# A change to a kernel

A Trainium2 kernel in raw Bass. Each change is traced through the code before it is run; then its result is given, and at the end why.

## The inputs

From the reference program:

~~~python
D_MODEL = 1024
BATCH = 1
SEQ = 2048
DEPTH = 1
CTX_LEN = 256
GRID_W = 64
F32 = jnp.float32
EPS = 1e-6
N_MOD = 6
D_MIX = D_MODEL
D_LRU = D_MIX // 2
LRU_BLOCKS = 8
LRU_BLOCK_DIM = D_LRU // LRU_BLOCKS
CONV_W = 4
LRU_C = 8.0
D_RET = D_MIX - D_LRU
RET_HEADS = 4
RET_HEAD_DIM = D_RET // RET_HEADS
RET_CHUNK = 128
ROPE_BASE = 10000.0
N_EXPERTS = 64
TOP_K = 6
N_GROUPS = 8
TOP_GROUPS = 4
D_EXPERT = D_MODEL // 4
D_SHARED = D_EXPERT
ROUTE_SCALE = 2.5
MOE_BLOCK = 128
kernel_name = "hybrid_lru_retention_moe_dit_block"
_drawn_inputs = setup_inputs
def setup_inputs(seed: int = 0) -> dict:
    key = jax.random.key(seed)
    ks = jax.random.split(key, 28)
    def nrm(k, shape, scale):
        return jax.random.normal(k, shape, F32) * scale
    u = jax.random.uniform(ks[15], (DEPTH, 2, D_LRU), F32, minval=0.9, maxval=0.999)
    s = u ** (1.0 / LRU_C)
    return {
        'x': nrm(ks[0], (BATCH, SEQ, D_MODEL), 1.0),
        'c': nrm(ks[1], (BATCH, D_MODEL), 1.0),
        'ctx': nrm(ks[2], (BATCH, CTX_LEN, D_MODEL), 1.0),
        'c_ctx': nrm(ks[3], (D_MODEL,), 1.0),
        'w_mod': nrm(ks[4], (DEPTH, D_MODEL, N_MOD * D_MODEL), D_MODEL ** -0.5),
        'b_mod': nrm(ks[5], (DEPTH, N_MOD * D_MODEL), 0.01),
        'norm_mix': 1.0 + nrm(ks[6], (DEPTH, D_MODEL), 0.01),
        'norm_ffn': 1.0 + nrm(ks[7], (DEPTH, D_MODEL), 0.01),
        'w_in': nrm(ks[8], (DEPTH, D_MODEL, 2 * D_LRU + 4 * D_RET), D_MODEL ** -0.5),
        'conv_w': nrm(ks[9], (DEPTH, CONV_W, D_LRU), CONV_W ** -0.5),
        'conv_b': nrm(ks[10], (DEPTH, D_LRU), 0.01),
        'lru_w_rec': nrm(ks[11], (DEPTH, 2, LRU_BLOCKS, LRU_BLOCK_DIM, LRU_BLOCK_DIM), LRU_BLOCK_DIM ** -0.5),
        'lru_b_rec': nrm(ks[12], (DEPTH, 2, D_LRU), 0.01),
        'lru_w_in': nrm(ks[13], (DEPTH, 2, LRU_BLOCKS, LRU_BLOCK_DIM, LRU_BLOCK_DIM), LRU_BLOCK_DIM ** -0.5),
        'lru_b_in': nrm(ks[14], (DEPTH, 2, D_LRU), 0.01),
        'lru_lambda': jnp.log(s) - jnp.log1p(-s),
        'w_out': nrm(ks[16], (DEPTH, D_MIX, D_MODEL), D_MIX ** -0.5),
        'w_router': nrm(ks[17], (DEPTH, D_MODEL, N_EXPERTS), D_MODEL ** -0.5),
        'b_router': nrm(ks[18], (DEPTH, N_EXPERTS), 0.01),
        'w_exp_gate': nrm(ks[19], (DEPTH, N_EXPERTS, D_MODEL, D_EXPERT), D_MODEL ** -0.5),
        'w_exp_up': nrm(ks[20], (DEPTH, N_EXPERTS, D_MODEL, D_EXPERT), D_MODEL ** -0.5),
        'w_exp_down': nrm(ks[21], (DEPTH, N_EXPERTS, D_EXPERT, D_MODEL), D_EXPERT ** -0.5),
        'w_sh_gate': nrm(ks[22], (DEPTH, D_MODEL, D_SHARED), D_MODEL ** -0.5),
        'w_sh_up': nrm(ks[23], (DEPTH, D_MODEL, D_SHARED), D_MODEL ** -0.5),
        'w_sh_down': nrm(ks[24], (DEPTH, D_SHARED, D_MODEL), D_SHARED ** -0.5),
        'norm_final': 1.0 + nrm(ks[25], (D_MODEL,), 0.01),
    }
def setup_inputs(seed=0):
    import zlib
    import numpy as np
    out = dict(_drawn_inputs(seed))
    spreads = {}
    factors = {'lru_b_rec': 6.16, 'lru_b_in': 4.414, 'norm_final': 5.312}
    for name, (base, spread) in spreads.items():
        noise = np.random.default_rng([zlib.crc32(name.encode()), seed]).standard_normal(out[name].shape)
        drawn = base * np.exp(spread * noise) if base else spread * noise
        out[name] = __import__('jax').numpy.asarray(drawn.astype(out[name].dtype))
    for name, factor in factors.items():
        out[name] = (out[name] * factor).astype(out[name].dtype)
    return out
~~~

## The kernel

This version passes the check below. Parts that the changes do not touch are left out, as marked.

~~~python
from contextlib import ExitStack
import numpy as np
import concourse.bass as bass
from concourse import mybir
F32 = mybir.dt.float32
F32R = mybir.dt.float32r
I32 = mybir.dt.int32
U32 = mybir.dt.uint32
ALU = mybir.AluOpType
ACT = mybir.ActivationFunctionType
AX = mybir.AxisListType
P = 128
D = 1024
KC = D // P
SEQ = 2048
CTX = 256
NT = SEQ // P
NC = CTX // P
# ... lines 19 to 25 left out
N_EXP = 64
# ... lines 27 to 29 left out
D_EXP = 256
EPS = 1e-6
ROUTE_SCALE = 2.5
NE = N_EXP + 1
LIST = SEQ
# ... lines 35 to 39 left out
class Count:
    def __init__(self, eng, sem, base=0):
        self.eng, self.sem, self.base, self.n = eng, sem, base, 0
    def of(self, instruction, next_apart=False):
        self.n += 1
        instruction.then_inc(self.sem, 1)
        self.eng.wait_ge(self.sem, self.base + self.n)
        if next_apart:
            self.eng.nop(nofuse=True)
# ... lines 49 to 51 left out
        eng.nop(nofuse=True)
# ... lines 53 to 69 left out
def passes():
    down = [NC + t for t in reversed(range(NT))]
    order = (down + [1, 0], [1, 0] + down, down[::-1], down)
# ... lines 73 to 89 left out
def front(nc, for_dma, io, mod_d, hx_d, xa_d, ga_d, kr_d, rec_d, yl_d, h2_d, sum_d, list_d, sf, ident):
    N_HEAD, N_REST = 4, 8
    HALF = KC // 2
# ... lines 93 to 96 left out
    before = [0] + [NCT + i * 2 * NCT for i in range(NG)]
# ... lines 98 to 102 left out
        first = sum(turns[i][:c])
        return range(first, first + turns[i][c]) if i + 1 < n_groups else range(0)
    def summed(i, c):
        first = 0 if i == 0 else (i - 1) * sum(sums) + sum(sums[:c])
# ... lines 107 to 140 left out
    with ExitStack() as ctx:
        def sb(name, shape, dt=F32, held_by=ctx):
            return held_by.enter_context(nc.sbuf_tensor(name, shape, dt))
        def sem(name):
            return ctx.enter_context(nc.semaphore(name))
        def dma_sem(name):
            return for_dma.enter_context(nc.semaphore(name))
# ... lines 148 to 151 left out
        with ExitStack() as first:
# ... lines 153 to 162 left out
            bcol = sb("b_mod_cols", [P, 2 * KC], held_by=first)
# ... lines 164 to 215 left out
        tanh_done, silu_own, silu_done, mm_done = sem("tanh_done"), sem("silu_own"), sem("silu_done"), sem("mm_done")
        row_done, col_done = sem("row_done"), sem("col_done")
        scale_own, scale_done, consts_set = sem("scale_own"), sem("scale_done"), sem("consts_set")
        sq_done, rstd_own, rstd_done, z_done, t_done = (sem(n) for n in "sq_done rstd_own rstd_done z_done t_done".split())
        wa_hi, wa_lo, h_done, hi_done, lo_done = (sem(n) for n in "wa_hi wa_lo h_done hi_done lo_done".split())
        p_done, xa_done, ga_done = sem("p_done"), sem("xa_done"), sem("ga_done")
        acc_done, sum_done, mod_copied, mod_turned, mod_done = (
            sem(n) for n in "acc_done modsum_done mod_copied mod_turned mod_done".split())
# ... lines 224 to 227 left out
        pads_set, fill_set, filled = sem("pads_set"), sem("fill_set"), dma_sem("filled")
# ... lines 229 to 237 left out
        rot_own, kr_done, kt_done, kt_copied = sem("rot_own"), sem("kr_done"), sem("kt_done"), sem("kt_copied")
        v_copied, vfb_done, kv_done, kvf_done = sem("v_copied"), sem("vfb_done"), sem("kv_done"), sem("kvf_done")
        sf_done, sbd_done, state_done, zeroed = sem("sf_done"), sem("sbd_done"), sem("state_done"), sem("sb_zeroed")
        qr_done, tg_done, sg_done = sem("qr_done"), sem("tg_done"), sem("sg_done")
        exp_lam, ch_own, ch_done, hb_done = sem("exp_lam"), sem("ch_own"), sem("ch_done"), sem("hb_done")
        u_own, u_done, gates_done, gt_done = sem("u_own"), sem("u_done"), sem("gates_done"), sem("gate_tanh_done")
        a_done, tl_done, a2_done, s2_done, beta_done = (sem(n) for n in "a_done tl_done a2_done s2_done beta_done".split())
        ib_done, b_done, scan_own, scan_done = sem("ib_done"), sem("b_done"), sem("scan_own"), sem("scan_done")
        hsum_done, y_done = sem("hsum_done"), sem("y_done")
# ... lines 247 to 273 left out
        def token(i):
            return first_tile[i] * P
        @block.sync
        def _(sp):
            sp.dma_start(cond[:], io["cond"]).then_inc(c_loaded, 16)
            def load_head(b):
                if b >= 4:
                    sp.wait_ge(mm_done, b - 3)
                sp.dma_start(head_raw(b)[0], io["w_mod_head"][b]).then_inc(wm_loaded[b], 16)
            def load_wa(m):
# ... lines 284 to 286 left out
                sp.dma_start(wa_raw[:, m % 2], io["w_a"][:, k, c]).then_inc(wa_loaded[m], 16)
            load_head(0)
            sp.dma_start(ident[:], io["ident"]).then_inc(i_loaded, 16)
            for b in range(1, 4):
                load_head(b)
            for dst, src in ((gain, "gain_mix"), (bcol, "b_mod_cols"), (brow, "b_mod_rows")):
                sp.dma_start(dst[:], io[src]).then_inc(m_loaded, 16)
# ... lines 294 to 300 left out
            def load_pass(p, m):
                sp.wait_ge(wa_lo, KC + p * HALF + m - 1)
                name, at = W_OF[p]
                sp.dma_start(wa_raw[:, m % 2], io[name][:, m * 2:m * 2 + 2, at:at + HD]).then_inc(wp_loaded[m % 2], 16)
            def load_rope(x):
                if x >= 2:
                    sp.wait_ge(*((kr_done, x - 1) if x < NT + 2 else (qr_done, x - NT - 1)))
                sp.dma_start(rope[:, x % 2], io["rope"][NT - 1 - x if x < NT else x - NT]).then_inc(rope_loaded[x % 2], 16)
            def load_kr(n):
                sp.dma_start(kri[:, n % 2], kr_d[S[FIRST[1] + n][2]]).then_inc(kri_loaded[n % 2], 16)
            def load_gates(c):
                sp.dma_start(wg[:].rearrange("p d g n -> p (d g n)"), io["lru_gates"][:, c * 4 * P:(c + 1) * 4 * P]).then_inc(g_loaded, 16)
# ... lines 313 to 324 left out
            for i, c in steps():
# ... lines 326 to 340 left out
                if i == n_groups - 1:
                    if c == 2:
                        sp.wait_ge(sum_done, N_REST)
                        for dst, src in ((small, "lru_small"), (zeta, "zeta"), (gc, "gc")):
                            sp.dma_start(dst[:], io[src]).then_inc(k_loaded, 16)
# ... lines 346 to 428 left out
        def _(pool):
            def load_x(i):
                if i >= 2:
                    pool.wait_ge(t_done, (i - 1) * KC)
                for j in range(tiles[i]):
                    pool.dma_start(xt[:, i % 2, j], io["xt"][first_tile[i] + j]).then_inc(x_loaded[i % 2][j], 16)
# ... lines 435 to 440 left out
            def load_rest(q):
# ... lines 442 to 445 left out
                src = io["w_mod_rest"][q // 2, :, q % 2 * HALF * 512:(q % 2 + 1) * HALF * 512]
                pool.dma_start(wr[:, q % 2].rearrange("p k n -> p (k n)"), src).then_inc(wr_loaded[q % 2], 16)
# ... lines 448 to 654 left out
        def _(dve):
# ... lines 656 to 663 left out
            def split_w(half, m):
                dve.wait_ge(wa_hi, half * HALF + m + 1)
                k, c = slice(m * 2, m * 2 + 2), slice(half * D_LRU, (half + 1) * D_LRU)
                dve.tensor_tensor(wa[1][:, k, c].bitcast(F32R), wa_raw[:, m % 2], wa[0][:, k, c],
                                  ALU.subtract).then_inc(wa_lo, 1)
            def split_pass(p, m):
# ... lines 670 to 673 left out
                dve.tensor_tensor(wa[1][:, k, c].bitcast(F32R), wa_raw[:, m % 2], wa[0][:, k, c],
                                  ALU.subtract).then_inc(wa_lo, 1)
# ... lines 676 to 682 left out
            def split_h(i, k):
# ... lines 684 to 688 left out
                dve.tensor_tensor(part(i, 1, k).bitcast(F32R), h[:, k % 2, 0:w].rearrange("p (j t) -> p j t", t=P),
                                  part(i, 0, k), ALU.subtract).then_inc(lo_done, 1)
# ... lines 691 to 739 left out
            def row(b):
# ... lines 741 to 759 left out
            dve.tensor_tensor(shift[:], head[:, 0], bcol[:, 0:KC, None].broadcast_to(both), ALU.add).then_inc(scale_done, 1)
# ... lines 761 to 857 left out
            for s, (p, n, tile) in enumerate(S):
                if s == 1:
                    settled(dve)
                if p in (0, 2):
# ... lines 862 to 868 left out
                    else:
                        dve.wait_ge(rope_loaded[x % 2], (x // 2 + 1) * 16)
                        done = kr_done if p == 0 else qr_done
                        rotate(dve, rotations, o[:, s % 2], tmp[:], ps_p[:, s % 2], rope[:, x % 2]).then_inc(done, 1)
                        dve.wait_ge(done, n + 1)
# ... lines 874 to 896 left out
        def _(pe):
# ... lines 898 to 925 left out
            def columns(b):
                pe.wait_ge(row_done, b + 1)
                for j in range(4):
                    at = (b * 4 + j) * 2
                    last = pe.transpose(ps_m[:, at:at + 2], h[0:2, b % 2, j * P:(j + 1) * P], ident[0:2, 0:2])
                last.then_inc(col_done, 1)
# ... lines 932 to 949 left out
            for i, c in steps():
# ... lines 951 to 960 left out
                if (i, c) == (n_groups - 1, 3):
                    pe.wait_ge(mod_copied, 1)
                    pe.transpose(turned_rows, mod_c[:], ident[:]).then_inc(mod_turned, 1)
# ... lines 964 to 1026 left out
class Routing:
    N_TOP = 21
    def __init__(self, nc, ctx, for_dma):
        def sb(name, shape, dt=F32):
            return ctx.enter_context(nc.sbuf_tensor(name, shape, dt))
        def sem(name):
            return ctx.enter_context(nc.semaphore(name))
# ... lines 1034 to 1040 stand in the diff
        self.s = sb("s_r", [P, N_EXP])
        self.sbias = sb("s_biased", [P, N_EXP])
        self.gt = sb("group_top", [P, N_GROUPS, 8])
        self.gs = sb("group_score", [P, N_GROUPS])
        self.m8 = sb("max8", [P, 8])
# ... lines 1046 to 1050 left out
        self.eq6 = sb("eq6", [P, 2, TOP_K, N_EXP])
        self.prod = sb("prod6", [P, TOP_K, N_EXP])
        self.chosen = sb("chosen", [P, N_EXP])
        self.sel = sb("sel", [P, TOP_K])
        self.ssum = sb("sel_sum", [P, 1])
        self.slot = sb("slot_f", [P, TOP_K])
        self.slot64 = sb("slot64", [P, N_EXP])
        self.slot_u = sb("slot_u", [P, 2, TOP_K], U32)
        self.entry = sb("entry", [P, 2, TOP_K, 2], U32)
        self.th_done, self.top_own, self.chosen_done, self.listed_ids, self.rank_done = (
            sem(n) for n in "th_done top_own chosen_done listed_ids rank_done".split())
        self.slot_own, self.slot_done, self.entry_done, self.carry_done = (
            sem(n) for n in "slot_own slot_done entry_done carry_done".split())
        self.listed = [for_dma.enter_context(nc.semaphore(f"listed{i}")) for i in range(2)]
    def semaphores(self):
        return [self.th_done, self.top_own, self.chosen_done, self.listed_ids, self.rank_done, self.slot_own,
                self.slot_done, self.entry_done, self.carry_done, *self.listed]
def wait_over_zero(eng, semaphore, value):
    if not isinstance(value, int) or value > 0:
# ... lines 1070 to 1072 left out
def choose(dve, R, t, b):
    tops = Count(dve, R.top_own, t * R.N_TOP)
# ... lines 1075 to 1100 left out
    dve.tensor_reduce(R.chosen[:], R.eq6[:, b].rearrange("p j e -> p e j"), AX.X, ALU.add).then_inc(R.chosen_done, 1)
# ... lines 1102 to 1114 left out
def place(dve, R, t, b, ps):
# ... lines 1116 to 1118 left out
    dve.tensor_tensor(R.carry[:], ps[:, N_EXP:2 * N_EXP], R.carry[:], ALU.add).then_inc(R.carry_done, 1)
    dve.wait_ge(R.carry_done, t + 1)
# ... lines 1121 to 1124 left out
    dve.tensor_copy(R.slot_u[:, b], R.slot[:]).then_inc(R.slot_done, 1)
def enlist(pool, R, t, b, list_d):
    pool.wait_ge(R.entry_done, t + 1)
    pool.tensor_copy(R.entry[:, b, :, 0], R.token[:, bass.ds(t, 1)].broadcast_to([P, TOP_K])).then_inc(R.listed_ids, 1)
# ... lines 1129 to 1133 left out
def mixer_out(nc, for_dma, io, mod_d, hx_d, rec_d, yl_d, h2_d, h2t_d, sum_d, list_d, sf, ident, R, pre, pre_loaded):
    with ExitStack() as ctx:
        def sb(name, shape, dt=F32):
            return ctx.enter_context(nc.sbuf_tensor(name, shape, dt))
        semaphores = []
        def sem(name, held_by=ctx):
            semaphores.append(held_by.enter_context(nc.semaphore(name)))
            return semaphores[-1]
        def dma_sem(name):
            return sem(name, for_dma)
# ... lines 1144 to 1184 left out
        (wo_hi, wo_lo, yl_hi, yl_lo, yt_lo, qt_done, qt_copied, qf_done, qb_done, s_done, at_done,
         o_done, sfd_done, sf_done, sqo_done, rh_own, rh_done, y_own, y_done, yt_done, yt_copied, u0_done, u1_done,
         x1m_done, x1_done, sqx_done, rstd_own, rstd_done, h2s_done, h2_done, ht_done, ht_copied, r_done) = (
            sem(n) for n in "wo_hi wo_lo yl_hi yl_lo yt_lo qt_done qt_copied qf_done qb_done "
            "s_done at_done o_done sfd_done sf_done sqo_done rh_own rh_done y_own y_done yt_done yt_copied u0_done "
            "u1_done x1m_done x1_done sqx_done rstdm_own rstdm_done h2s_done h2_done ht_done ht_copied r_done".split())
        consts_set, a2_done = sem("consts_set"), sem("a2_done")
        h2_stored = [dma_sem("h2_stored0"), dma_sem("h2_stored1")]
        x1_stored = [dma_sem("x1_stored0"), dma_sem("x1_stored1")]
        ht_stored = dma_sem("h2t_stored")
# ... lines 1195 to 1201 stand in the diff
            for n in range(-1, 5):
                step(n, n % 2)
            with eng.Fori(0, (NT - 6) // 2) as r:
                step(r * 2 + 5, 1)
                step(r * 2 + 6, 0)
# ... lines 1207 to 1210 left out
        def on(n, lag):
            return not isinstance(n, int) or 0 <= n - lag < NT
        def wait(eng, semaphore, value):
            if not isinstance(value, int) or value > 0:
                eng.wait_ge(semaphore, value)
        def row(t):
            return bass.ds(t, 1)
        @block.sync
        def _(sp):
            def step(n, par):
                if on(n, -1):
                    wait_apart(sp, o_done, n)
                    wait_apart(sp, y_done, n)
                    if not isinstance(n, int) or n >= 1:
                        wait_apart(sp, sf_done, n + 1)
                    src = rec_d[row(n + 1)].rearrange("a p n -> (a p) n")
                    sp.dma_start(rec[:, 1 - par], src).then_inc(rec_loaded[1 - par], 16)
                    wait(sp, x1_done, n)
                    wait(sp, u1_done, n)
                    src = io["xt"][row(n + 1 + NC)].rearrange("a p n -> (a p) n")
                    sp.dma_start(x[:, 1 - par], src).then_inc(x_loaded[1 - par], 16)
                    src = yl_d[row(n + 1)].rearrange("a p n -> (a p) n")
                    sp.dma_start(yl_raw[:, 1 - par], src).then_inc(x_loaded[1 - par], 16)
                if on(n, 1):
                    wait_apart(sp, x1_done, n)
                    sp.dma_start(sum_d[bass.ds((n - 1) * P, P)], x1[:, 1 - par]).then_inc(x1_stored[1 - par], 16)
                    sp.wait_ge(h2_done, n)
                    sp.dma_start(h2_d[bass.ds((n - 1) * P, P)], h2[:, 1 - par]).then_inc(h2_stored[1 - par], 16)
                if on(n, 2):
                    sp.wait_ge(ht_copied, (n - 1) * 2)
                    dst = h2t_d[row(n - 2)].rearrange("a p n -> (a p) n")
                    sp.dma_start(dst, h2_t[:].rearrange("p k t -> p (k t)")).then_inc(ht_stored, 16)
# ... lines 1243 to 1249 stand in the diff
            for k in range(4):
                sp.dma_start(wo_raw(k), io["w_out"][:, k]).then_inc(wo_loaded[k], 16)
            for dst, src in ((g1[:], mod_d[0:1, 0 * D:1 * D].broadcast_to([P, D])),
                             (b2[:], mod_d[0:1, 1 * D:2 * D].broadcast_to([P, D])),
                             (a2[:], mod_d[0:1, 2 * D:3 * D].broadcast_to([P, D])),
                             (gain[:], io["gain_ffn"].broadcast_to([P, D]))):
                sp.dma_start(dst, src).then_inc(rows_loaded, 16)
            step(0, 0)
            for k in range(4, KC):
                sp.wait_ge(wo_lo, k - 3)
                sp.dma_start(wo_raw(k), io["w_out"][:, k]).then_inc(wo_loaded[k - 4], 16)
            for n in range(1, 3):
                step(n, n % 2)
            sp.dma_start(pre[:].rearrange("p a n -> p (a n)"), io["experts"][0, :, 0:4 * D]).then_inc(pre_loaded, 16)
# ... lines 1264 to 1273 left out
        def _(pool):
            pool.memset(mhalf[:], -0.5).then_inc(consts_set, 1)
            pool.wait_ge(c_loaded, 16 * N_CONST)
            pool.wait_ge(consts_set, 1)
            def step(n, par):
# ... lines 1279 to 1288 left out
                if isinstance(n, int) and n == 1:
                    pool.wait_ge(rows_loaded, 16 * N_ROWS)
# ... lines 1291 to 1311 left out
        def _(act):
            def step(n, par):
# ... lines 1314 to 1348 left out
                if on(n, 2):
                    act.wait_ge(r_done, n - 1)
                    wait(act, entry_done, n - 2)
                    act.activation(th[:], ps_s[:, 0:N_EXP], ACT.Tanh, scale=0.5).then_inc(th_done, 1)
# ... lines 1353 to 1358 left out
        def _(dve):
            dve.wait_ge(c_loaded, 16 * N_CONST)
            dve.tensor_copy(sfs[:, 0], sf[:]).then_inc(sf_done, 1)
            def step(n, par):
                if on(n, 1):
                    dve.wait_ge(yt_copied, n)
                    wait(dve, u1_done, n - 1)
                    dve.tensor_tensor(y_t[1][:].bitcast(F32R), ps_y[:], y_t[0][:], ALU.subtract).then_inc(yt_lo, 1)
                if on(n, 0):
# ... lines 1368 to 1377 left out
                    dve.tensor_tensor(yl[1][:, par].bitcast(F32R), yl_raw[:, par], yl[0][:, par], ALU.subtract).then_inc(yl_lo, 1)
# ... lines 1379 to 1405 left out
                if isinstance(n, int) and n == 0:
                    for k in range(KC):
                        dve.wait_ge(wo_hi, k + 1)
                        dve.tensor_tensor(wo[1][:, k].bitcast(F32R), wo_raw(k), wo[0][:, k], ALU.subtract).then_inc(wo_lo, 1)
                    dve.wait_ge(rows_loaded, 16 * N_ROWS)
# ... lines 1411 to 1414 left out
        def _(pe):
# ... lines 1416 to 1422 left out
            pe.wait_ge(c_loaded, 16 * N_CONST)
            def step(n, par):
# ... lines 1425 to 1432 left out
                if on(n, 1):
# ... lines 1434 to 1440 left out
                    wait(pe, carry_done, n - 3)
# ... lines 1442 to 1477 left out
                if on(n, 3):
                    pe.wait_ge(yt_lo, min(n, NT) if isinstance(n, int) else n)
                    rank(pe, R, n - 3, ps_y)
                if on(n, 2):
                    pe.wait_ge(ht_copied, (n - 1) * 2)
                    wait(pe, th_done, n - 2)
                    pe.wait_ge(at_done, min(n + 1, NT) if isinstance(n, int) else n + 1)
# ... lines 1485 to 1488 left out
def layout(inputs):
# ... lines 1490 to 1508 left out
    out["lru_small"] = np.concatenate([
# ... lines 1510 to 1513 left out
    gates = np.zeros((P, 4, 2, 2, P), np.float32)
# ... lines 1515 to 1520 left out
    out["w_qg"] = rows(np.concatenate([w_in[:, 1024:1536], w_in[:, 2560:]], 1))
# ... lines 1522 to 1527 left out
    for up, down in ((("w_sh_gate", "w_sh_up"), "w_sh_down"), (("w_exp_gate", "w_exp_up"), "w_exp_down")):
        gu = np.concatenate([a[n][0].reshape(-1, 8, P, 256) for n in up], 3).transpose(0, 2, 1, 3)
        dn = a[down][0].reshape(-1, 2, P, 1024).transpose(0, 2, 1, 3)
        both.append(np.concatenate([gu.reshape(-1, P, 4096), dn.reshape(-1, P, 2048)], 2))
    out["experts"] = np.concatenate(both)
    out.update(constants())
    return out
def constants():
    out = {}
    f = 10000.0 ** (-np.arange(32) / 32.0)
    t = np.arange(2048)
    ang = np.stack([(t // 64)[:, None] * f, (t % 64)[:, None] * f], 1)
    cos = np.repeat(np.cos(ang)[:, :, None], 2, 2).reshape(2048, 128)
    sin = np.stack([-np.sin(ang), np.sin(ang)], 2).reshape(2048, 128)
    out["rope"] = np.concatenate([cos, sin], 1).reshape(16, P, 256).astype(np.float32)
    g = np.log1p(-np.exp2(-(5.0 + 2.0 * np.arange(4))))
    i = np.arange(P, dtype=np.float64)
    s = 128.0 ** -0.5
    out["zeta"] = (s * np.exp(np.concatenate([(127 - i)[:, None] * g, i[:, None] * g], 1))).astype(np.float32)
    out["gc"] = np.repeat(np.exp(128 * g)[None], P, 0).astype(np.float32)
    dist = np.abs(i[:, None] - i[None])
    out["dmat"] = (s * np.exp(dist[:, None] * g[None, :, None])).reshape(P, 512).astype(np.float32)
# ... lines 1550 to 1556 stand in the diff
    return out
def experts(nc, for_dma, io, mod_d, h2_d, h2t_d, sum_d, list_d, ident, R, pre, pre_loaded, blocks_row, ends_row):
    RING = 2
    WE = KC * 2 * D_EXP
    WD = D_EXP // P * D
    W = WE + WD
# ... lines 1563 to 1568 stand in the diff
        semaphores = []
        def sem(name, held_by=ctx):
            semaphores.append(held_by.enter_context(nc.semaphore(name)))
            return semaphores[-1]
        def dma_sem(name):
            return sem(name, for_dma)
        w_raw = sb("w_exp", [P, RING * W])
        w = [sb("w_exp_hi", [P, RING * W]), sb("w_exp_lo", [P, RING * W])]
# ... lines 1577 to 1582 left out
        hg = sb("h_gated", [P, 2, D_EXP])
        h_t = [sb("h_exp_t_hi", [P, 2, D_EXP]), sb("h_exp_t_lo", [P, 2, D_EXP])]
        nt = sb("nt", [P, NE])
        nti = sb("nt_i", [P, N_EXP], I32)
        end = sb("end", [P, NE])
# ... lines 1588 to 1593 stand in the diff
        ps_x = ctx.enter_context(nc.psum_tensor("ps_x", [P, 2, 512], F32))
        ps_y = ctx.enter_context(nc.psum_tensor("ps_y", [P, 2, 512], F32))
        ps_t = ctx.enter_context(nc.psum_tensor("ps_ht", [P, 512], F32))
        ps_r = ctx.enter_context(nc.psum_tensor("ps_rank", [P, 512], F32))
        gu_loaded = [dma_sem(f"gu_loaded{i}") for i in range(RING)]
        wd_loaded = [dma_sem(f"wd_loaded{i}") for i in range(RING)]
        xs_loaded = [dma_sem(f"xs_loaded{i}") for i in range(STAGES)]
        take_loaded = [dma_sem("take_loaded0"), dma_sem("take_loaded1")]
        give_loaded = [dma_sem("give_loaded0"), dma_sem("give_loaded1")]
        gathered = [dma_sem("gathered0"), dma_sem("gathered1")]
        g2_loaded = dma_sem("g2_loaded")
        xt_done, xt_hi, xt_lo, h_done, th_done, hs_own, hg_done = (
            sem(n) for n in "ext_done ext_hi ext_lo eh_done eth_done ehs_own ehg_done".split())
# ... lines 1607 to 1612 stand in the diff
        block = ctx.enter_context(nc.Block())
        def pairs(eng):
            routed = eng.value_load(ends_row[0:1, NE:NE + 1], min_val=N_EXP, max_val=MAXB - NT)
            return (routed + 1) // 2
        def iterations(eng, step, after=lambda k: None):
# ... lines 1618 to 1627 left out
        def wait(eng, semaphore, value):
            if not isinstance(value, int) or value > 0:
                eng.wait_ge(semaphore, value)
        def table(eng):
            eng.wait_ge(rows_done, N_ROWS_DONE)
        def expert_of(eng, k):
            if isinstance(k, int) and k <= NT:
                return int(k == NT)
# ... lines 1636 to 1642 stand in the diff
            e, first = at
            if isinstance(first, bool):
                if first:
                    for i in pieces:
                        split(e, i)
                return
            with eng.If(first):
                for i in pieces:
                    split(e, i)
        def piece(e, i):
            return bass.ds(e % RING * W + i * CHUNK, CHUNK)
        def raw(e, i):
            if isinstance(e, int) and e == 0 and i < N_GU:
                return pre[:, i]
            return w_raw[:, piece(e, i)]
        def stage(k):
            return w_raw[:, k % STAGES * D:(k % STAGES + 1) * D]
        def loaded(eng, e, loads):
            for i in range(RING):
                wait(eng, loads[i], (e + RING - i) // RING * 16)
        def slots(eng, k):
            first = eng.value_load(blocks_row[0:1, 1, bass.ds(k, 1)], min_val=0, max_val=LIST * NE // P + TAIL - 1)
# ... lines 1665 to 1672 stand in the diff
                sp.dma_start(stage(k), h2t_d[k]).then_inc(xs_loaded[k % STAGES], 16)
            def load_free(e, slot):
                sp.wait_ge(gu_lo, (e - RING + 1) * N_GU)
                load(e, slot, 0, WE, gu_loaded)
                sp.wait_ge(wd_lo, (e - RING + 1) * N_D)
                load(e, slot, WE, WD, wd_loaded)
            for k in range(2):
                load_shared(k)
            load(0, 0, WE, WD, wd_loaded)
# ... lines 1682 to 1696 stand in the diff
                    load_free(r * RING + i, i)
            for e in range(NE // RING * RING, NE):
                load_free(e, e % RING)
        @block.gpsimd
        def _(pool):
            pool.memset(ones[:], 1.0).then_inc(rows_done, 1)
            def split(e, i):
                pool.wait_ge(wd_hi, e * N_D + i - N_GU + 1)
                pool.tensor_tensor(w[1][:, piece(e, i)].bitcast(F32R), raw(e, i), w[0][:, piece(e, i)],
                                   ALU.subtract).then_inc(wd_lo, 1)
            for i in range(N_GU, N_GU + N_D):
                split(0, i)
            def add(k):
                wait(pool, added, k * 16)
# ... lines 1711 to 1718 stand in the diff
                add(k)
            for b in range(2):
                pool.wait_ge(R.listed[b], 16 * TOP_K * NT // 2)
            table(pool)
            def load_take(k, par, r):
                if r is not None:
                    pool.wait_ge(gathered[par], r * 16)
                pool.dma_start(take[:, par], slots(pool, k)).then_inc(take_loaded[par], 16)
            def gather(k, par, r):
                pool.wait_ge(take_loaded[par], (r + 1) * 16)
                wait_apart(pool, xt_done, (k - (NT + 1)) * 2)
                pool.indirect_dma_start(xg[:, par], None, h2_d[:, :],
                                        bass.IndirectOffsetOnAxis(take[:, par, 0:1], 0)).then_inc(gathered[par], 16)
            load_take(NT, 0, None)
            load_take(NT + 1, 1, None)
            pool.wait_ge(gu_lo, N_GU)
            gather(NT, 0, 0)
            gather(NT + 1, 1, 0)
# ... lines 1737 to 1742 stand in the diff
                load_take(k + 3, 1 - par, r + 1 + par)
                if before is not None:
                    at_change(pool, before, split, range(N_GU, N_GU + N_D))
                wait(pool, added, (k - 1) * 16)
                pool.dma_start(give[:, par], slots(pool, k)).then_inc(give_loaded[par], 16)
                if isinstance(k, int) and k == NT:
# ... lines 1749 to 1751 left out
            def scatter(k, par):
                wait(pool, added, k * 16)
                wait_apart(pool, y_done, (k + 1) * 2)
                pool.indirect_dma_start(sum_d[:, :], bass.IndirectOffsetOnAxis(give[:, par, 0:1], 0),
# ... lines 1756 to 1768 left out
        def _(act):
            def split_gu(e, i):
                if i == 0:
                    if isinstance(e, int) and e == 0:
                        act.wait_ge(pre_loaded, 16)
                    else:
                        act.wait_ge(gu_loaded[0], e // RING * 16)
                        act.wait_ge(gu_loaded[1], (e + 1) // RING * 16)
                act.activation(w[0][:, piece(e, i)].bitcast(F32R), raw(e, i), ACT.Copy).then_inc(gu_hi, 1)
            def split_d(e, i):
                if i == N_GU:
                    loaded(act, e, wd_loaded)
# ... lines 1781 to 1825 left out
        def _(dve):
            own = Count(dve, hs_own)
            def split(e, i):
                dve.wait_ge(gu_hi, e * N_GU + i + 1)
                dve.tensor_tensor(w[1][:, piece(e, i)].bitcast(F32R), raw(e, i), w[0][:, piece(e, i)],
                                  ALU.subtract).then_inc(gu_lo, 1)
            def copy_xt(k, par):
                wait(dve, h_done, k - 1)
                for b in range(2):
                    c = slice(b * 512, (b + 1) * 512)
                    dve.wait_ge(xt_hi, k * 2 + 1 + b)
                    src = stage(k)[:, c] if isinstance(k, int) and k < NT else ps_x[:, b]
                    dve.tensor_tensor(x_t[1][:, par, c].bitcast(F32R), src, x_t[0][:, par, c],
                                      ALU.subtract).then_inc(xt_lo, 1)
            def copy_ht(k, par):
                dve.wait_ge(ht_hi, k + 1)
                wait(dve, d_done, k - 1)
                dve.tensor_tensor(h_t[1][:, par].bitcast(F32R), ps_t[:, 0:D_EXP], h_t[0][:, par],
                                  ALU.subtract).then_inc(ht_lo, 1)
# ... lines 1845 to 1852 left out
            def weigh(k, par, r):
                if isinstance(k, int) and k < NT:
# ... lines 1855 to 1863 left out
            def step(k, par, r):
                if isinstance(k, int) and k == NT + 1:
                    table(dve)
                here = change(dve, k)
                at_change(dve, here, split, range(3))
                if not isinstance(k, int) or k > 0:
# ... lines 1870 to 1873 left out
                own.of(dve.scalar_tensor_tensor(hg[:, par], th[:, par], 1.0, ps_h[:, par, 0:D_EXP], ALU.add, ALU.mult))
                dve.scalar_tensor_tensor(hg[:, par], hg[:, par], 0.5, ps_h[:, par, D_EXP:2 * D_EXP],
                                         ALU.mult, ALU.mult).then_inc(hg_done, 1)
                copy_xt(k + 1, 1 - par)
# ... lines 1878 to 1885 stand in the diff
                tabs.of(dve.tensor_scalar(nti[:], nt[:, 1:NE], float(P - 1 - LIST), None, ALU.add))
# ... lines 1887 to 1918 stand in the diff
            copy_xt(0, 0)
            for i in range(N_GU):
                split(0, i)
            n = iterations(dve, step, after)
# ... lines 1923 to 1925 left out
        def _(pe):
            def transposes(k, par, r):
                pe.wait_ge(gathered[par], (r + 1) * 16)
                for b in range(2):
                    wait(pe, xt_lo, k * 2 - 1 + b)
                    for j in range(4):
                        c = (b * 4 + j) * P
                        last = pe.transpose(ps_x[:, b, j * P:(j + 1) * P], xg[:, par, c:c + P], ident[:])
                    last.then_inc(xt_done, 1)
            def products(out, x, w_part, w_at, chunks, stride, start=False, stop=False):
                for j in range(chunks):
                    last = pe.matmul(out, x[:, j * P:(j + 1) * P].bitcast(F32R),
                                     w_part[:, bass.ds(w_at + j * stride, 512)].bitcast(F32R),
                                     start=(start and j == 0), stop=(stop and j == chunks - 1))
                return last
            def transposes_h(k, par):
                pe.wait_ge(hg_done, k + 1)
                wait(pe, ht_lo, k)
                for j in range(2):
                    last = pe.transpose(ps_t[:, j * P:(j + 1) * P], hg[:, par, j * P:(j + 1) * P], ident[:])
                last.then_inc(ht_done, 1)
            def at_slot(e, first):
                return e * W + first if isinstance(e, int) else pe.snap(e % RING * W + first)
            def down(k, par):
                e = expert_of(pe, k)
                at = at_slot(e, WE)
                pe.wait_ge(ht_lo, k + 1)
                pe.wait_ge(wd_lo, (e + 1) * N_D)
# ... lines 1954 to 1959 left out
            def step(k, par, r):
                if isinstance(k, int) and k == NT + 1:
                    table(pe)
                e = expert_of(pe, k)
                at = at_slot(e, 0)
                pe.wait_ge(gu_hi, (e + 1) * N_GU)
# ... lines 1966 to 1968 left out
                pe.wait_ge(gu_lo, (e + 1) * N_GU)
                products(ps_h[:, par], x_t[0][:, par], w[1], at, KC, 512)
                if not isinstance(k, int) or k > 0:
# ... lines 1972 to 1974 left out
                if not isinstance(k, int) or k >= NT - 1:
                    transposes(k + 1, 1 - par, 0 if r is None else r + par)
                if not isinstance(k, int) or k > 0:
                    down(k - 1, 1 - par)
# ... lines 1979 to 1987 stand in the diff
                            last = pe.matmul(ps_r[0:1, i * P:(i + 1) * P], bcol[:, c, j:j + 1], ident[:], start=True, stop=True)
                    last.then_inc(brow_done, 1)
            n = iterations(pe, step, after)
            transposes_h(n * 2 + (NT - 1), 1)
            down(n * 2 + (NT - 1), 1)
def final(nc, for_dma, io, sum_d, out):
    with ExitStack() as ctx:
        def sb(name, shape, dt=F32):
            return ctx.enter_context(nc.sbuf_tensor(name, shape, dt))
        semaphores = []
        def sem(name, held_by=ctx):
            semaphores.append(held_by.enter_context(nc.semaphore(name)))
            return semaphores[-1]
        def dma_sem(name):
            return sem(name, for_dma)
# ... lines 2003 to 2009 left out
        half_set, sq_done, r_own, r_done, o_done = (
            sem(n) for n in "halff_set sqf_done rf_own rf_done of_done".split())
# ... lines 2012 to 2016 left out
        def _(sp):
            for t in range(NT):
                sp.dma_start(x[:, t], sum_d[t * P:(t + 1) * P]).then_inc(x_loaded[t], 16)
                if t == 1:
                    sp.dma_start(gain[:], io["gain_final"].broadcast_to([P, D])).then_inc(g_loaded, 16)
# ... lines 2022 to 2048 left out
def build(nc, io, out):
    def dram(name, shape, dt=F32):
        return nc.dram_tensor(name, shape, dt).ap()
# ... lines 2052 to 2062 left out
    with ExitStack() as for_dma, ExitStack() as ctx:
        ident = ctx.enter_context(nc.sbuf_tensor("ident", [P, P], F32))
        sf = ctx.enter_context(nc.sbuf_tensor("sf_ctx", [P, HD], F32))
        front(nc, for_dma, io, mod_d, hx_d, xa_d, ga_d, kr_d, rec_d, yl_d, h2_d, sum_d, list_d, sf, ident)
        blocks_row = ctx.enter_context(nc.sbuf_tensor("blocks_row", [1, 2, 2 * P], I32))
        ends_row = ctx.enter_context(nc.sbuf_tensor("ends_row", [1, NE + 1], I32))
        with ExitStack() as routing:
            R = Routing(nc, routing, for_dma)
            pre = routing.enter_context(nc.sbuf_tensor("w_shared_raw", [P, 4, D], F32))
            pre_loaded = for_dma.enter_context(nc.semaphore("pre_loaded"))
# ... lines 2073 to 2075 left out
def kernel(**inputs):
# ... lines 2077 to 2079 left out
    arrays, io = {}, {}
    for name, a in layout(inputs).items():
        a = np.ascontiguousarray(a)
        arrays["in_" + name] = a
        io[name] = nc.dram_tensor("in_" + name, a.shape, mybir.dt.from_np(a.dtype), kind="ExternalInput").ap()
# ... lines 2085 to 2088 left out
~~~

## The check

Each version is built for the chip and then run in the instruction-level simulator with its race detector on. The run must end, and the outputs must be finite and agree with the reference within bounds. A version can fail by a data race, a semaphore race, a deadlock, NaN or inf, wrong values, a read of memory that it has not written, or a refusal by the build. The simulator fills memory that was never written with NaN and refuses most reads of bytes that still belong to an earlier tile.

## Change 1, to the kernel above

~~~diff
--- before.py
+++ after.py
@@ -1034,7 +1034,8 @@
         self.br = sb("b_router_s", [P, N_EXP])
         self.order = sb("order_s", [P, 2, P])
         self.iota = sb("iota_s", [P, N_EXP])
-        self.kcol = sb("kcol_s", [P, 2])
+        self.kcol = sb("kcol_s", [P, 3])
+        self.rank_at = sb("rank_at_s", [P, N_EXP])
         self.token = sb("token_s", [P, NT], U32)
         self.carry = sb("carry", [P, N_EXP])
         self.th = sb("tanh_s", [P, N_EXP])
@@ -1195,7 +1196,7 @@
         th_done, entry_done, carry_done, rank_done = R.th_done, R.entry_done, R.carry_done, R.rank_done
         th = R.th
         rows_loaded = dma_sem("m_rows_loaded")
-        N_CONST, N_ROWS = 10, 4
+        N_CONST, N_ROWS = 11, 4
         clear(nc, semaphores + R.semaphores())
         block = ctx.enter_context(nc.Block())
         def iterations(eng, step):
@@ -1243,7 +1244,7 @@
             step(-1, 1)
             for dst, src in ((dmat[:], io["dmat"]), (xi[:].rearrange("p d n -> p (d n)"), io["xi"]), (gc[:], io["gc"]),
                              (R.order[:].rearrange("p d n -> p (d n)"), io["order"]), (R.iota[:], io["iota"]),
-                             (R.kcol[:], io["kcol"]), (R.token[:], io["token"]), (R.carry[:], io["list_base"]),
+                             (R.kcol[:], io["kcol"]), (R.rank_at[:], io["rank_at"]), (R.token[:], io["token"]), (R.carry[:], io["list_base"]),
                              (wr[:].rearrange("p k n -> p (k n)"), io["w_router"]),
                              (R.br[:], io["b_router"].broadcast_to([P, N_EXP]))):
                 sp.dma_start(dst, src).then_inc(c_loaded, 16)
@@ -1550,7 +1551,8 @@
     out["order"] = np.concatenate([i[:, None] < i[None], np.ones((P, P), bool)], 1).astype(np.float32)
     out["iota"] = np.repeat(np.arange(64, dtype=np.float32)[None], P, 0)
     out["list_base"] = (out["iota"] + 1) * 2048
-    out["kcol"] = np.stack([i, i + P], 1).astype(np.float32)
+    out["kcol"] = np.stack([i, i + P, i + 1], 1).astype(np.float32)
+    out["rank_at"] = np.repeat(np.array([[int(f"{p:06b}"[::-1], 2) for p in range(64)]], np.float32), P, 0)
     out["token"] = (np.arange(16)[None] * P + np.arange(P)[:, None]).astype(np.uint32)
     xi = np.exp(np.stack([(i + 1)[None] * g[:, None], (128 - i)[None] * g[:, None]]))
     out["xi"] = np.repeat(xi.reshape(1, -1), P, 0).astype(np.float32)
@@ -1563,6 +1565,7 @@
     CHUNK = 1024
     N_GU, N_D = WE // CHUNK, WD // CHUNK
     STAGES = WE // D
+    FIRST_SPLIT = NT - 4
     with ExitStack() as ctx:
         def sb(name, shape, dt=F32):
             return ctx.enter_context(nc.sbuf_tensor(name, shape, dt))
@@ -1588,6 +1591,16 @@
         ones = sb("ones65", [P, NE])
         cmp = sb("cmp", [P, 2, NE])
         cmpn = sb("cmp_nt", [P, 2, NE])
+        key = sb("size_key", [P, N_EXP])
+        own_key = sb("size_key_own", [P, N_EXP])
+        kc = sb("size_key_col", [P, 1])
+        ncol = sb("nt_col", [P, 1])
+        rnk = sb("size_rank", [P, 1])
+        by_size = sb("by_size", [P, 2, N_EXP])
+        er = sb("expert_row", [P, NE + 1])
+        de = sb("expert_steps", [P, NE])
+        cmpe = sb("cmp_expert", [P, 2, NE])
+        ecol = sb("expert_cols", [P, 2])
         bcol = sb("block_cols", [P, 2, 2])
         scol = sb("start_cols", [P, 2])
         ps_h = ctx.enter_context(nc.psum_tensor("ps_h", [P, 2, 512], F32))
@@ -1607,6 +1620,7 @@
         ht_done, ht_hi, ht_lo, d_done, y_done = (sem(n) for n in "eht_done eht_hi eht_lo ed_done ey_done".split())
         gu_hi, gu_lo, wd_hi, wd_lo = (sem(n) for n in "gu_hi gu_lo wd_hi wd_lo".split())
         tab_own, bcol_done, brow_done, rows_done = sem("tab_own"), sem("bcol_done"), sem("brow_done"), sem("rows_done")
+        sized, ordered = sem("sized"), sem("ordered")
         N_ROWS_DONE = 4
         added = dma_sem("added")
         clear(nc, semaphores)
@@ -1636,7 +1650,7 @@
             return eng.value_load(blocks_row[0:1, 0, bass.ds(k, 1)], min_val=0, max_val=NE - 1)
         def change(eng, k):
             if isinstance(k, int) and k <= NT:
-                return expert_of(eng, k) + 1, k in (0, NT)
+                return expert_of(eng, k) + 1, k in (FIRST_SPLIT, NT)
             e = expert_of(eng, k)
             return e + 1, (e - expert_of(eng, k - 1)) * (NE - 1 - e)
         def at_change(eng, at, split, pieces):
@@ -1665,8 +1679,10 @@
             return list_d[bass.ds(first * P, P)]
         @block.sync
         def _(sp):
+            def expert_at(e):
+                return sp.value_load(ends_row[0:1, bass.ds(e, 1)], min_val=0, max_val=NE - 1)
             def load(e, slot, first, size, done):
-                src = io["experts"][bass.ds(e, 1)].rearrange("a p n -> (a p) n")
+                src = io["experts"][bass.ds(expert_at(e) if not isinstance(e, int) or e else 0, 1)].rearrange("a p n -> (a p) n")
                 to = slot * W + first
                 sp.dma_start(w_raw[:, to:to + size], src[:, first:first + size]).then_inc(done[slot], 16)
             def load_shared(k):
@@ -1682,15 +1698,17 @@
             sp.dma_start(g2[:], mod_d[0:1, 3 * D:4 * D].broadcast_to([P, D])).then_inc(g2_loaded, 16)
             for k in range(2, STAGES):
                 load_shared(k)
-            load(1, 1, 0, WE, gu_loaded)
-            load(1, 1, WE, WD, wd_loaded)
             for k in range(STAGES, NT):
                 sp.wait_ge(xt_lo, (k - STAGES + 1) * 2)
                 load_shared(k)
+                if k == 11:
+                    table(sp)
+                    load(1, 1, 0, WE, gu_loaded)
+                    load(1, 1, WE, WD, wd_loaded)
             sp.wait_ge(xt_lo, NT * 2)
-            sp.dma_start(w_raw[:, 0:WE], io["experts"][2, :, 0:WE]).then_inc(gu_loaded[0], 16)
+            load(2, 0, 0, WE, gu_loaded)
             sp.wait_ge(wd_lo, N_D)
-            sp.dma_start(w_raw[:, WE:W], io["experts"][2, :, WE:W]).then_inc(wd_loaded[0], 16)
+            load(2, 0, WE, WD, wd_loaded)
             load_free(3, 1)
             with sp.Fori(2, NE // RING) as r:
                 for i in range(RING):
@@ -1711,8 +1729,6 @@
                 pool.wait_ge(y_done, (k + 1) * 2)
                 pool.dma_start(sum_d[k * P:(k + 1) * P], y[:, k % 2], accum_op=ALU.add).then_inc(added, 16)
             enlist(pool, R, NT - 2, 0, list_d)
-            for i in range(N_GU, N_GU + N_D):
-                split(1, i)
             add(0)
             enlist(pool, R, NT - 1, 1, list_d)
             for k in range(1, 4):
@@ -1737,6 +1753,9 @@
             load_take(NT + 2, 0, 1)
             for k in range(4, NT - 1):
                 add(k)
+                if k == FIRST_SPLIT:
+                    for i in range(N_GU, N_GU + N_D):
+                        split(1, i)
             def step(k, par, r):
                 before = change(pool, k - 1) if not isinstance(k, int) or k > NT else None
                 gather(k + 2, par, r + 1)
@@ -1878,8 +1897,7 @@
                 at_change(dve, here, split, range(3, N_GU))
                 if not isinstance(k, int) or k > 0:
                     weigh(k - 1, 1 - par, None if r is None or (isinstance(k, int) and k == NT) else r - (1 - par))
-            def counts():
-                tabs = Count(dve, tab_own)
+            def sizes(tabs):
                 dve.wait_ge(R.carry_done, NT)
                 dve.wait_ge(rows_done, 1)
                 tabs.of(dve.scalar_tensor_tensor(nt[:, 1:NE], R.iota[:], -float(LIST), R.carry[:], ALU.mult, ALU.add))
@@ -1887,32 +1905,51 @@
                 tabs.of(dve.tensor_scalar(nti[:], nti[:], 7, None, ALU.arith_shift_right))
                 tabs.of(dve.tensor_copy(nt[:, 1:NE], nti[:]))
                 tabs.of(dve.tensor_scalar(nt[:, 1:NE], nt[:, 1:NE], 1.0, None, ALU.max))
+                tabs.of(dve.scalar_tensor_tensor(key[:], nt[:, 1:NE], float(N_EXP), R.iota[:], ALU.mult, ALU.subtract))
+                tabs.of(dve.tensor_tensor(own_key[:], key[:], ident[:, 0:N_EXP], ALU.mult))
+                tabs.of(dve.tensor_reduce(kc[:], own_key[:], AX.X, ALU.add))
+                tabs.of(dve.tensor_tensor(own_key[:], nt[:, 1:NE], ident[:, 0:N_EXP], ALU.mult))
+                tabs.of(dve.tensor_reduce(ncol[:], own_key[:], AX.X, ALU.add))
+                tabs.of(dve.tensor_scalar(own_key[:], key[:], kc[:], None, ALU.is_gt))
+                tabs.of(dve.tensor_reduce(rnk[:], own_key[:], AX.X, ALU.add))
+                dve.tensor_scalar(by_size[:, 0], R.rank_at[:], rnk[:], ncol[:], ALU.is_equal, ALU.mult).then_inc(sized, 1)
+                dve.tensor_scalar(by_size[:, 1], R.rank_at[:], rnk[:], R.kcol[:, 2:3], ALU.is_equal, ALU.mult).then_inc(sized, 1)
+            def counts(tabs):
+                dve.wait_ge(ordered, 1)
+                tabs.of(dve.tensor_copy(nt[:, 1:NE], ps_r[:, 0:N_EXP]))
                 tabs.of(dve.memset(nt[:, 0:1], float(NT)))
+                tabs.of(dve.tensor_copy(er[:, 1:NE], ps_r[:, N_EXP:2 * N_EXP]))
+                tabs.of(dve.memset(er[:, 0:1], 0.0))
+                tabs.of(dve.memset(er[:, NE:NE + 1], float(NE)))
                 tabs.of(dve.tensor_tensor_scan(end[:], ones[:], nt[:], 0.0, ALU.mult, ALU.add))
-                return tabs
+                tabs.of(dve.tensor_tensor(de[:], er[:, 1:NE + 1], er[:, 0:NE], ALU.subtract))
             def columns(tabs):
                 for c in range(2):
                     tabs.of(dve.tensor_scalar(cmp[:, c], end[:], R.kcol[:, c:c + 1], None, ALU.is_le))
                     tabs.of(dve.tensor_tensor(cmpn[:, c], cmp[:, c], nt[:], ALU.mult))
                     tabs.of(dve.tensor_reduce(bcol[:, c, 0:1], cmp[:, c], AX.X, ALU.add))
                     tabs.of(dve.tensor_reduce(scol[:, c:c + 1], cmpn[:, c], AX.X, ALU.add))
+                    tabs.of(dve.tensor_tensor(cmpe[:, c], cmp[:, c], de[:], ALU.mult))
+                    tabs.of(dve.tensor_reduce(ecol[:, c:c + 1], cmpe[:, c], AX.X, ALU.add))
                     tabs.of(dve.tensor_tensor(scol[:, c:c + 1], R.kcol[:, c:c + 1], scol[:, c:c + 1], ALU.subtract))
-                    tabs.of(dve.scalar_tensor_tensor(bcol[:, c, 1:2], bcol[:, c, 0:1], float(LIST // P), scol[:, c:c + 1],
+                    tabs.of(dve.scalar_tensor_tensor(bcol[:, c, 1:2], ecol[:, c:c + 1], float(LIST // P), scol[:, c:c + 1],
                                                      ALU.mult, ALU.add))
                     dve.tensor_scalar(bcol[:, c, 0:1], bcol[:, c, 0:1], float(NE - 1), None, ALU.min).then_inc(bcol_done, 1)
-                dve.tensor_copy(ends_row[:, 0:NE], end[0:1, :]).then_inc(rows_done, 1)
+                dve.tensor_copy(ends_row[:, 0:NE], er[0:1, 0:NE]).then_inc(rows_done, 1)
                 dve.tensor_scalar(ends_row[:, NE:NE + 1], end[0:1, NE - 1:NE], float(-NT), None, ALU.add).then_inc(rows_done, 1)
-            tabs = []
+            tabs = Count(dve, tab_own)
             def after(k):
                 if k == 0:
                     choose(dve, R, NT - 1, 1)
                 if k == 1:
                     place(dve, R, NT - 1, 1, ps_r)
                 if k == 2:
-                    tabs.append(counts())
-                if k == 3:
-                    columns(tabs[0])
+                    sizes(tabs)
+                if k == 4:
+                    counts(tabs)
                 if k == 5:
+                    columns(tabs)
+                if k == 7:
                     dve.wait_ge(brow_done, 1)
                     dve.tensor_copy(blocks_row[:].rearrange("p w (c k) -> p c w k", c=2),
                                     ps_r[0:1, :].rearrange("p (c w k) -> p c w k", c=2, w=2)).then_inc(rows_done, 1)
@@ -1979,9 +2016,13 @@
             def after(k):
                 if k == 1:
                     rank(pe, R, NT - 1, ps_r)
-                if k == 4:
+                if k == 3:
+                    pe.wait_ge(sized, 2)
+                    pe.wait_ge(R.carry_done, NT)
+                    pe.matmul(ps_r[:, 0:2 * N_EXP], R.order[:, 1], by_size[:].rearrange("p a e -> p (a e)"),
+                              start=True, stop=True).then_inc(ordered, 1)
+                if k == 6:
                     pe.wait_ge(bcol_done, 2)
-                    pe.wait_ge(R.carry_done, NT)
                     for c in range(2):
                         for j in range(2):
                             i = c * 2 + j
~~~

### Trace

1. The hunks, in order:
 - `Routing`: `kcol` widens to `[P, 3]`; new SBUF tensor `rank_at` `[P, 64]`.
 - `mixer_out`: `N_CONST` 10 to 11; one more constant DMA on `c_loaded`.
 - `constants()`: third `kcol` column `i + 1`; new `rank_at`, the 6-bit reversal.
 - `experts`: `FIRST_SPLIT = NT - 4` = 12; ten small SBUF tensors; semaphores `sized`, `ordered`; `change` splits expert 1 at step 12 instead of 0.
 - sync: `load` takes the expert number from `ends_row`; expert 1 loads after `table(sp)` at k = 11; expert 2 uses `load`.
 - gpsimd: `split(1, i)` moves from before `add(0)` to after `add(12)`.
 - vector: `counts` becomes `sizes` and `counts`; tables run in `after` at 2, 4, 5, 7 (was 2, 3, 5).
 - tensor: a new matmul into `ps_r` at 3; the row matmuls move from 4 to 6.

2. Constants. The printed DMA list now has dmat, xi, gc, order, iota, kcol, rank_at, token, carry, wr, br: 11, matching `N_CONST = 11`. `np.repeat` of a `[1, 64]` array gives `[128, 64]`, the shape of `rank_at_s`. `kcol` is `[128, 3]` on both sides. Every wait uses `16 * N_CONST`, so both new constants land before use.

3. Do the ranks come out right? `key = nt * 64 - e`, with `nt >= 1`, so every key is distinct and at least 1. On partition p below 64, the identity mask leaves `kc = key[p]`, and `rnk` counts the greater keys, 0 to 63. On partitions 64 to 127 the mask gives `kc = 0`, so `rnk = 64`, which no `rank_at` value equals. Both `by_size` halves are then 0 there. The matmul with the all-ones `R.order[:, 1]` sums the partitions, giving one term per column: the block count, and `e + 1`, the row of that expert in `io["experts"]`. Closed.

4. Are the new operands legal? The two `tensor_scalar` instructions take two `[P, 1]` fp32 pointers each; the Trainium skill (VectorE) requires a shared dtype, which holds. The matmul output is 128 fp32 columns, within one bank. The vector copies read one PSUM operand each. Closed.

5. Is `ps_r` ordered? `place` uses it in `after(1)`. The new matmul waits `sized` 2 and `carry_done` NT, both raised on the vector engine after `place` began. `place` lines 1116 to 1118 are left out, so its exact reads cannot be listed. `counts` waits `ordered` 1 and copies with `tabs.of` waits. The row matmuls wait `bcol_done` 2, raised after those copies. `blocks_row` is copied after `brow_done`. No race is visible.

6. Are the vector-to-vector reads ordered? Each new intermediate is written through `tabs.of`, which waits for its own increment. `by_size` needs no vector wait, as only PE reads it, after `sized`. In `columns`, `ecol` is waited before `bcol[:, c, 1:2]`. The final `min` into `bcol[:, c, 0:1]` follows waited reads. Closed.

7. Sync queue. STAGES = 4096 / 1024 = 4. At k = 11 the wait is `xt_lo >= (11 - 4 + 1) * 2` = 16, that is `copy_xt(7)`, which the vector engine issues in step 6. Then `table(sp)` waits `rows_done >= 4`. Stages up to 11 are already requested, so steps through 10 have their inputs. Expert 1 is first split in step 12. By itself this wait can be met if the tables finish after step 7. Expert 0 needs no table since `load` uses 0 for it.

8. Who raises `rows_done` to 4? The gpsimd `memset(ones[:], 1.0)` gives 1; the two `ends_row` writes at the end of `columns` give 3, in `after(5)`; the `blocks_row` copy gives 4, now in `after(7)`. Before the change that copy was in `after(5)`.

9. PE and vector among themselves: `sized` from vector `after(2)`, PE `after(3)`, vector `after(4)`, vector `after(5)` raising `bcol_done`, PE `after(6)`, vector `after(7)`. Each hop goes forward, so no cycle between these two.

10. The gpsimd queue also calls `table(pool)`. Its printed order is `add(0)`, `enlist(pool, R, NT - 1, 1, list_d)`, `for k in range(1, 4): add(k)`, the `R.listed` waits, `table(pool)`, takes and gathers, then `for k in range(4, NT - 1): add(k)`. The range `(1, 4)` is unchanged. So until `rows_done` is 4, only adds 0, 1, 2, 3 can be issued, and `added` reaches at most 4 × 16 = 64.

11. Can the vector engine reach `after(7)` with `added` at 64? `add` sends `y[:, k % 2]`, so the shared results use two slots. `step(k)` calls `weigh(k - 1, ...)`.
 - Step 1: `weigh(0)`, slot 0.
 - Step 5: `weigh(4)`, slot 0, needs add 2 finished, `added >= 48`. The former `after(5)` followed this and needed no more.
 - Step 6: `weigh(5)`, slot 1, needs add 3 finished, `added >= 64`. Available.
 - Step 7: `weigh(6)`, slot 0, needs add 4 finished, `added >= 80`, because add 4 reads slot 0.
 Add 4 stands behind `table(pool)`, which needs the copy in `after(7)`, which stands behind `weigh(6)` on the vector queue.

12. Is the wait in `weigh` certain? Lines 1855 to 1863 are left out. The slot index in `add` fixes what correctness demands: the next writer of slot 0 must see the earlier DMA finished. The Trainium skill (DMA) says the completion semaphore is the ordering available, and the only one printed for these DMAs is `added`. A version that passes a race detector likely holds the writer of `y` back by it; the scatter side's `wait(pool, added, (k - 1) * 16)` shows the same two-slot distance. The body of `iterations` is also left out; the reading is that `after(k)` follows `step(k)`, as its name and the earlier placement fit.

13. Could anything else release the cycle? `rows_done` has no other printed increment, and gpsimd issues no add 4 elsewhere before the table. The sync queue also stops at `table(sp)`. So vector waits for `added`, gpsimd for `rows_done`, and the increment belongs to vector. The cycle is closed.

14. Remaining places. The moved `split(1, i)` waits `wd_hi` up to 4 (N_D = 2), from the expert 1 split, and is needed by `down(NT)` in step 17; after the tables this would be fine. `ends_row` holds 66 entries: 0 to 64 expert rows, 65 the routed count; `expert_at(e)` stays within them. SBUF growth is a little over 2 KiB per partition, and a total cannot be formed.

15. Weighing. Values, ranks and new buffers close. The one fault is the table moved two steps later while gpsimd still issues only four adds ahead of it: two `y` slots allow steps through 6, and the table needs step 7. If the omitted `weigh` wait stands where two slots require it, this happens on every schedule, before any routed block runs. The forecast is a hang around step 7; the remaining doubt lies in the omitted lines.

Verdict before the run: it deadlocks (chance of passing: 9 in 100).

### Result

The version deadlocked.

~~~text
DeadlockException: Deadlock detected!
simulate(): machine quiescent with 5 timeline(s) still parked — deadlock:
  Core 0: DVE waits for PL, PL waits for DVE.
  The program has branches, so an instruction said to be still to come may never run.
  Core 0: DVE is stuck at I-11355 (EventSemaphore, just before kernel.py:1871): added (Sem201) is 64 and must be >= 80. PL I-9809 (DMACopy, kernel.py:1730) would add 16, but comes 21 instructions after I-9750, where PL is stuck; 15 more instructions would add to it.
  Core 0: PL is stuck at I-9750 (TensorLoad, kernel.py:1678): rows_done (Sem130) is 3 and must be >= 4. DVE I-11359 (TensorCopy, kernel.py:1954) would add 1, but comes 3 instructions after I-11355, where DVE is stuck.
  Core 0: SP is stuck at I-9458 (TensorLoad, kernel.py:1683): rows_done (Sem130) is 3 and must be >= 4. DVE I-11359 (TensorCopy, kernel.py:1954) would add 1, but comes 3 instructions after I-11355, where DVE is stuck.
  Core 0: PE is stuck at I-12384 (EventSemaphore, just before kernel.py:1974): eht_lo (Sem140) is 7 and must be >= 8. DVE I-11362 (TensorTensor, kernel.py:1862) would add 1, but comes 5 instructions after I-11355, where DVE is stuck; 12 more instructions would add to it.
  Core 0: ACT is stuck at I-10415 (EventSemaphore, just before kernel.py:1819): eht_done (Sem142) is 8 and must be >= 9. PE I-12420 (Matmult, kernel.py:1982) would add 1, but comes 32 instructions after I-12384, where PE is stuck; 11 more instructions would add to it.
~~~

## Trying a fix

Step 11 found it: DVE holds `weigh(6)` for `added` 80 with 64 present, while PL waits in `table(pool)` for `rows_done` 4 with 3 present, from the copy moved to `if k == 7:`. A fifth add must precede the table; that keeps the new schedule.

~~~diff
--- before.py
+++ after.py
@@ -1732,5 +1732,5 @@
             add(0)
             enlist(pool, R, NT - 1, 1, list_d)
-            for k in range(1, 4):
+            for k in range(1, 5):
                 add(k)
             for b in range(2):
@@ -1752,5 +1752,5 @@
             gather(NT + 1, 1, 0)
             load_take(NT + 2, 0, 1)
-            for k in range(4, NT - 1):
+            for k in range(5, NT - 1):
                 add(k)
                 if k == FIRST_SPLIT:
~~~

`add(4)` needs `added` 64 and `y_done` 10, the latter from `weigh(4)` in step 5, so neither needs the table. It brings `added` to 80, which releases `weigh(6)` and the copy. Adds 5 to 14 follow, each index once, and `FIRST_SPLIT` stays in that range. No memory or semaphore is added. The remaining risk is a fault hidden behind the hang, in the dynamic expert loads or the delayed split. Chance of passing: 86 in 100.

The patched version passed the check.

The pass confirms that a fifth add ahead of the table ends the cycle and shows no second fault behind it; it was not run on a chip. The patch cures the hang and gives up no part of the change: the table needs add 4 anyway. That `weigh(4)` raises `y_done` to 10 rests on left-out lines, so it is likely.

## Why change 1 failed

The rule comes from the code: an engine meets its waits in program order, so an increment placed behind a wait cannot satisfy that wait.

Before the change the `blocks_row` copy stood in `after(5)`, behind `weigh(4)`, which by the same count needs three adds finished; the four ahead of the table sufficed.

A chip would be harmed: the cycle is in the program's own semaphores, and the Trainium skill's page on hangs names unsatisfiable waits as a cause. Not run there.

The trace in hindsight. The forecast was right, and by the real cause. Step 11 decided it, and steps 8 and 10 hold with it.

Step 12 rested on left-out lines: the wait in the weighing path and the body of `iterations`. The result settles that a wait with that value exists and that the `blocks_row` copy follows it on the vector queue. Steps 7 and 13 on the sync queue are borne out too: SP is parked at the table. The patched version settles the values, operands and ordering that steps 2 to 6 judged, and the space whose total step 14 could not form, as far as the build and the simulator check them.

To carry over. When work that raises a semaphore moves to a later step, recount how many buffer-recycling operations the waiting engine issues before that wait, and compare with what the producer needs to reach the new step. Here two `y` slots and four early adds allowed `weigh(5)`, while the moved copy came after `weigh(6)`.
